# Finding the smallest score above the searched threshold for the last two top-k query blocks (DVE mask loop)

A Trainium2 kernel in raw Bass, reviewed for correctness before it was run.

## The reference

~~~python
import jax, jax.numpy as jnp
from jax import lax
import numpy as np
D_MODEL = 1024
BATCH = 1
SEQ = 1024
DEPTH = 1
CHUNK = 64
EPS = 1e-6
ROPE_THETA = 10000.0
GLA_HEADS = 4
GLA_DK = 64
GLA_DV = 128
GLA_GATE_RANK = 16
GLA_TAU = 16.0
DSA_HEADS = 4
DSA_HEAD_DIM = 128
IDX_HEADS = 4
IDX_DIM = 64
TOPK_MAX = 256
Q_BLOCK = 128
D_FF = 4 * D_MODEL
GLA_QK = GLA_HEADS * GLA_DK
GLA_V = GLA_HEADS * GLA_DV
DSA_Q = DSA_HEADS * DSA_HEAD_DIM
IDX_Q = IDX_HEADS * IDX_DIM
SPLITS = (GLA_QK, GLA_QK, GLA_V, GLA_GATE_RANK, GLA_V, DSA_Q, DSA_HEAD_DIM, DSA_HEAD_DIM, IDX_Q, IDX_DIM, IDX_HEADS)
D_IN = sum(SPLITS)
D_MIX = GLA_V + DSA_Q
kernel_name = 'hymba_gla_dsa_sandwich_block'
def rmsnorm(x, w):
    xf = x.astype(jnp.float32)
    y = xf * lax.rsqrt(jnp.mean(xf * xf, axis=-1, keepdims=True) + EPS)
    return (y * w.astype(jnp.float32)).astype(x.dtype)
def layernorm(x, w, b):
    xf = x.astype(jnp.float32)
    mu = jnp.mean(xf, axis=-1, keepdims=True)
    var = jnp.mean(jnp.square(xf - mu), axis=-1, keepdims=True)
    y = (xf - mu) * lax.rsqrt(var + EPS)
    return (y * w.astype(jnp.float32) + b.astype(jnp.float32)).astype(x.dtype)
def rope(x, pos):
    d = x.shape[-1]
    inv = ROPE_THETA ** (-jnp.arange(0, d, 2, dtype=jnp.float32) / d)
    ang = pos.astype(jnp.float32)[:, None] * inv[None, :]
    cos = jnp.cos(ang)[None, :, None, :]
    sin = jnp.sin(ang)[None, :, None, :]
    x1, x2 = jnp.split(x.astype(jnp.float32), 2, axis=-1)
    out = jnp.concatenate([x1 * cos - x2 * sin, x2 * cos + x1 * sin], axis=-1)
    return out.astype(x.dtype)
def gla_mixer(q, k, v, g_log, r, norm_w):
    B, S = q.shape[0], q.shape[1]
    N = S // CHUNK
    def to_chunks(t, d):
        return t.astype(jnp.float32).reshape(B, N, CHUNK, GLA_HEADS, d).transpose(0, 3, 1, 2, 4)
    qc = to_chunks(q, GLA_DK) * (GLA_DK ** -0.5)
    kc = to_chunks(k, GLA_DK)
    vc = to_chunks(v, GLA_DV)
    gc = to_chunks(g_log, GLA_DK)
    bcum = jnp.cumsum(gc, axis=3)
    b_last = bcum[..., -1:, :]
    q_dec = qc * jnp.exp(bcum)
    k_inv = kc * jnp.exp(-bcum)
    k_end = kc * jnp.exp(b_last - bcum)
    causal = jnp.tril(jnp.ones((CHUNK, CHUNK), dtype=bool))
    attn = jnp.where(causal, jnp.einsum('bhnid,bhnjd->bhnij', q_dec, k_inv), 0.0)
    o_intra = jnp.einsum('bhnij,bhnjv->bhniv', attn, vc)
    u = jnp.einsum('bhnjd,bhnjv->nbhdv', k_end, vc)
    decay = jnp.exp(b_last[..., 0, :]).transpose(2, 0, 1, 3)
    def step(state, inp):
        dec, uc = inp
        return dec[..., None] * state + uc, state
    s0 = jnp.zeros(u.shape[1:], jnp.float32)
    _, s_in = lax.scan(step, s0, (decay, u))
    o_inter = jnp.einsum('bhnid,nbhdv->bhniv', q_dec, s_in)
    o = (o_intra + o_inter).transpose(0, 2, 3, 1, 4).reshape(B, S, GLA_HEADS, GLA_DV)
    o = rmsnorm(o, norm_w).reshape(B, S, GLA_V) * jax.nn.silu(r.astype(jnp.float32))
    return o
def dsa_mixer(q, k, v, qi, ki, wi):
    B, S = q.shape[0], q.shape[1]
    n_sel = min(TOPK_MAX, S // 4)
    nb = S // Q_BLOCK
    key_chunk = jnp.arange(S) // CHUNK
    kf = ki.astype(jnp.float32)
    def blocks(t):
        return t.reshape((B, nb, Q_BLOCK) + t.shape[2:]).swapaxes(0, 1)
    def one_block(args):
        qb, qib, wib, qchunk = args
        allowed = key_chunk[None, :] <= qchunk[:, None]
        idx_logits = jnp.einsum('bqhd,bsd->bqhs', qib.astype(jnp.float32), kf)
        score = jnp.einsum('bqh,bqhs->bqs', wib.astype(jnp.float32), jax.nn.relu(idx_logits))
        score = jnp.where(allowed[None], score, -jnp.inf)
        _, sel = lax.top_k(score, n_sel)
        valid = key_chunk[sel] <= qchunk[None, :, None]
        k_sel = jax.vmap(lambda kb, ib: kb[ib])(k, sel)
        v_sel = jax.vmap(lambda vb, ib: vb[ib])(v, sel)
        logits = jnp.einsum('bqhd,bqkd->bqhk', qb.astype(jnp.float32), k_sel.astype(jnp.float32)) * (DSA_HEAD_DIM ** -0.5)
        logits = jnp.where(valid[:, :, None, :], logits, -jnp.inf)
        p = jax.nn.softmax(logits, axis=-1)
        return jnp.einsum('bqhk,bqkd->bqhd', p, v_sel.astype(jnp.float32))
    out = lax.map(one_block, (blocks(q), blocks(qi), blocks(wi), key_chunk.reshape(nb, Q_BLOCK)))
    return out.swapaxes(0, 1).reshape(B, S, DSA_Q)
def setup_inputs(seed: int = 0) -> dict:
    key = jax.random.key(seed)
    ks = jax.random.split(key, 16)
    f32 = jnp.float32
    def gain(k, shape):
        return 1.0 + 0.02 * jax.random.normal(k, shape, f32)
    return {
        'x': jax.random.normal(ks[0], (BATCH, SEQ, D_MODEL), f32),
        'norm_mix_pre': gain(ks[1], (DEPTH, D_MODEL)),
        'w_in': jax.random.normal(ks[2], (DEPTH, D_MODEL, D_IN), f32) * D_MODEL ** -0.5,
        'gla_gate_w2': jax.random.normal(ks[3], (DEPTH, GLA_GATE_RANK, GLA_QK), f32) * GLA_GATE_RANK ** -0.5,
        'gla_gate_b': 0.1 * jax.random.normal(ks[4], (DEPTH, GLA_QK), f32),
        'gla_norm_w': gain(ks[5], (DEPTH, GLA_DV)),
        'idx_k_norm_w': gain(ks[6], (DEPTH, IDX_DIM)),
        'idx_k_norm_b': 0.02 * jax.random.normal(ks[7], (DEPTH, IDX_DIM), f32),
        'w_out': jax.random.normal(ks[8], (DEPTH, D_MIX, D_MODEL), f32) * D_MIX ** -0.5,
        'norm_mix_post': gain(ks[9], (DEPTH, D_MODEL)),
        'norm_ffn_pre': gain(ks[10], (DEPTH, D_MODEL)),
        'w_ff1': jax.random.normal(ks[11], (DEPTH, D_MODEL, D_FF), f32) * D_MODEL ** -0.5,
        'w_ff2': jax.random.normal(ks[12], (DEPTH, D_FF, D_MODEL), f32) * D_FF ** -0.5,
        'norm_ffn_post': gain(ks[13], (DEPTH, D_MODEL)),
    }
def reference(x, norm_mix_pre, w_in, gla_gate_w2, gla_gate_b, gla_norm_w, idx_k_norm_w, idx_k_norm_b,
              w_out, norm_mix_post, norm_ffn_pre, w_ff1, w_ff2, norm_ffn_post):
    B, S = x.shape[0], x.shape[1]
    pos = jnp.arange(S)
    offsets = [int(o) for o in np.cumsum(SPLITS)[:-1]]
    for l in range(DEPTH):
        h = rmsnorm(x, norm_mix_pre[l])
        proj = h @ w_in[l]
        (g_q, g_k, g_v, g_lr, g_r, d_q, d_k, d_v, i_q, i_k, i_w) = jnp.split(proj, offsets, axis=-1)
        g_log = jax.nn.log_sigmoid((g_lr @ gla_gate_w2[l] + gla_gate_b[l]).astype(jnp.float32)) / GLA_TAU
        gla_out = gla_mixer(g_q.reshape(B, S, GLA_HEADS, GLA_DK), g_k.reshape(B, S, GLA_HEADS, GLA_DK), g_v,
                            g_log.reshape(B, S, GLA_HEADS, GLA_DK), g_r, gla_norm_w[l])
        d_q = rope(d_q.reshape(B, S, DSA_HEADS, DSA_HEAD_DIM), pos)
        d_k = rope(d_k[:, :, None, :], pos)[:, :, 0, :]
        i_q = rope(i_q.reshape(B, S, IDX_HEADS, IDX_DIM), pos)
        i_k = rope(layernorm(i_k, idx_k_norm_w[l], idx_k_norm_b[l])[:, :, None, :], pos)[:, :, 0, :]
        i_w = i_w * (IDX_HEADS ** -0.5 * IDX_DIM ** -0.5)
        dsa_out = dsa_mixer(d_q, d_k, d_v, i_q, i_k, i_w)
        mixed = jnp.concatenate([gla_out, dsa_out], axis=-1).astype(x.dtype) @ w_out[l]
        x = x + rmsnorm(mixed, norm_mix_post[l])
        hf = rmsnorm(x, norm_ffn_pre[l]) @ w_ff1[l]
        ff = jnp.square(jax.nn.relu(hf)) @ w_ff2[l]
        x = x + rmsnorm(ff, norm_ffn_post[l])
    return x
_drawn_inputs = setup_inputs
def setup_inputs(seed=0):
    import zlib
    import numpy as np
    out = dict(_drawn_inputs(seed))
    spreads = {}
    factors = {'gla_norm_w': 3.386,
     'idx_k_norm_w': 200.0,
     'idx_k_norm_b': 200.0,
     'norm_mix_post': 10.294,
     'norm_ffn_pre': 43.38,
     'norm_ffn_post': 54.207}
    for name, (base, spread) in spreads.items():
        noise = np.random.default_rng([zlib.crc32(name.encode()), seed]).standard_normal(out[name].shape)
        drawn = base * np.exp(spread * noise) if base else spread * noise
        out[name] = __import__('jax').numpy.asarray(drawn.astype(out[name].dtype))
    for name, factor in factors.items():
        out[name] = (out[name] * factor).astype(out[name].dtype)
    return out
~~~

## The kernel before

This version passed the check below.

Parts that the change does not touch are left out, as marked.

~~~python
from contextlib import ExitStack
import numpy as np
import concourse.bass as bass
from concourse import mybir
F32 = mybir.dt.float32
F32R = mybir.dt.float32r
BF16 = mybir.dt.bfloat16
I32 = mybir.dt.int32
U8 = mybir.dt.uint8
I8 = mybir.dt.int8
ALU = mybir.AluOpType
ACT = mybir.ActivationFunctionType
AX = mybir.AxisListType
P = 128
S = 1024
D = 1024
ST = S // P
KT = D // P
HALF = 512
EPS = 1e-6
CHUNK = 64
GLA_HEADS, GLA_DK, GLA_DV, GATE_RANK, GLA_TAU = 4, 64, 128, 16, 16.0
DSA_HEADS, DSA_DIM = 4, 128
IDX_HEADS, IDX_DIM = 4, 64
TOPK = min(256, S // 4)
D_FF = 4 * D
ROPE_THETA = 10000.0
SPLITS = (256, 256, 512, 16, 512, 512, 128, 128, 256, 64, 4)
(OFF_GQ, OFF_GK, OFF_GV, OFF_GLR, OFF_GR, OFF_DQ, OFF_DK, OFF_DV, OFF_IQ, OFF_IK, OFF_IW) = (
    int(o) for o in np.cumsum((0,) + SPLITS[:-1]))
SMALL = 128 + IDX_DIM + IDX_HEADS
KEY_BITS = 31
NEG_BIG = -1.0e30
LOWEST = -3.4028234663852886e38
U_IQ, U_SMALL, U_GLR, U_DQ, U_DK, U_GV, U_GQ, U_GK, U_GR, U_OUT, U_FFN = (
    0, 2, 4, 5, 9, 10, 14, 16, 18, 22, 30)
RING_A = 6
RING_B = 8
UNITS_PER_GROUP = 8
GROUPS = D_FF // (4 * P)
def rope_rows(dim, heads_per_tile):
    inv = np.power(10000.0, (-np.arange(0, dim, 2, dtype=np.float32) / np.float32(dim)).astype(np.float64)).astype(np.float32)
    ang = (np.arange(S, dtype=np.float32)[:, None] * inv[None, :]).astype(np.float64)
    cos, sin = np.cos(ang).astype(np.float32), np.sin(ang).astype(np.float32)
    cos2 = np.concatenate([cos, cos], 1)
    sin2 = np.concatenate([-sin, sin], 1)
    return (np.ascontiguousarray(np.tile(cos2.T, (heads_per_tile, 1))),
            np.ascontiguousarray(np.tile(sin2.T, (heads_per_tile, 1))), cos2, sin2)
def shape_constants():
# ... lines 50 to 52 left out
    return {
# ... lines 54 to 56 left out
        "bit_f": np.ascontiguousarray(np.tile(bit[:KEY_BITS], (P, 1))),
        "bit_next": np.ascontiguousarray(np.tile(bit[1:].astype(np.int32), (P, 1))),
    }
def hybrid_block(nc, t_in, out):
# ... lines 61 to 66 left out
    qk_raw = nc.dram_tensor("qk_raw", (5, P, S), F32, kind="Internal").ap()
    gv_raw = nc.dram_tensor("gv_raw", (S, 512), F32, kind="Internal").ap()
    gr_silu = nc.dram_tensor("gr_silu", (S, 512), F32, kind="Internal").ap()
    x1_d = nc.dram_tensor("x1_d", (S, D), F32, kind="Internal").ap()
    base = ExitStack()
    with base:
        used = set()
        def sb_in(stack):
            def sb(name, shape, dtype=F32):
                assert name not in used
                used.add(name)
                return stack.enter_context(nc.sbuf_tensor(name, shape, dtype))
            return sb
        def sem(name):
            return base.enter_context(nc.semaphore(name))
        sb = sb_in(base)
        ps = base.enter_context(nc.psum_tensor("ps", [P, 8, HALF], F32))
# ... lines 84 to 89 left out
        STAT_A, STAT_R, STAT_M, STAT_X, STAT_F = 0, 8, 16, 24, 32
# ... lines 91 to 101 left out
        decay = sb("decay", [P, 2, 16])
        key = sb("key", [P, 6], I32)
        reject = sb("reject", [P, 6], I32)
        zero_key = sb("zero_key", [P, 6], I32)
        above = sb("above", [P, 2])
        short = sb("short", [P, 2], I32)
        count = sb("count", [P, 6])
        need = sb("need", [P, 8])
        bit_f = sb("bit_f_sb", [P, KEY_BITS])
        bit_next = sb("bit_next_sb", [P, KEY_BITS], I32)
        junk8 = sb("junk8", [P, 2304], U8)
        sign_junk = sb("sign_junk", [P, 2, S], I8)
        gate_mem = ExitStack()
# ... lines 115 to 187 left out
        op.enter_context(nc.sbuf_tensor("ring_a_hold", [P, RING_A * 2048], F32))
# ... lines 189 to 225 left out
        STEPS = [("iq",), ("small",), ("glr",), ("gates",), ("dqk", 0), ("ikt",), ("dqk", 1),
                 ("scores",), ("dqk", 2), ("dqk", 3), ("dqk", 4), ("gv",), ("gq", 0), ("gq", 1),
                 ("gk", 0), ("gk", 1), ("gr",), ("kend",)]
        SO = [0, 128]
# ... lines 230 to 232 left out
        PIECES = [(b, c, min(HALF, (b + 1) * P - c)) for b in range(2, 8) for c in range(0, (b + 1) * P, HALF)]
# ... lines 234 to 243 left out
        FFN_RAW_BASE = [raw_landed(U_FFN - 2)[1], raw_landed(U_FFN - 1)[1]]
# ... lines 245 to 248 left out
        STORES = 2 * 5 + ST
        PT_JOBS = sum(b + 1 for b in range(ST))
        AUX_BEFORE_SCORES = 4 + 2
        LAST_PROJ_JOB, PROJ_BEFORE_GQ, jobs = {}, None, 0
        FIRST_PROJ_JOB = {}
        for step in STEPS:
# ... lines 255 to 258 left out
            elif step[0] in ("glr", "dqk", "gq", "gk"):
                if step == ("gq", 0):
                    PROJ_BEFORE_GQ = jobs
# ... lines 262 to 270 left out
        HI_AT_JOB = {u: max(FIRST_PROJ_JOB[u] - 6, LAST_PROJ_JOB.get(u - RING_A, 0)) for u in range(2, U_OUT)}
# ... lines 272 to 398 left out
        def _(pe):
# ... lines 400 to 562 left out
            def dsa_logits(b):
                pe.wait_ge(q["roped"], b + 1)
                w = (b + 1) * P
                for h in range(DSA_HEADS):
# ... lines 567 to 569 left out
                    for c in range(0, w, HALF):
                        cw = min(HALF, w - c)
                        m = pe.matmul(ps[:, 2 * (j % 2) + c // HALF, 0:cw], qk_in[:, b % 2, h, :], k_t[:, c:c + cw],
                                      start=True, stop=True)
# ... lines 574 to 659 left out
        def _(act):
# ... lines 661 to 681 left out
            for s in range(ST):
                act.wait_ge(x_sem[s % 3], 16 * (s // 3 + 1))
                if s:
                    act.wait_ge(q["stats_done"], s)
                sum_squares(junk8[:, 0:2 * D].bitcast(BF16), x_in[:, s % 3, :], stat[:, STAT_A + s:STAT_A + s + 1],
                            D ** -0.5).then_inc(q["stats_done"], 1)
                if s:
# ... lines 689 to 933 left out
        def _(pool):
# ... lines 935 to 939 left out
            def rsqrt(dst, src, width=1):
                link(pool.tensor_scalar(src, src, EPS, None, ALU.add))
                return pool.tensor_tensor(dst, src, half_neg[:, 0:width], ALU.pow)
            def split(u):
# ... lines 944 to 954 left out
            pool.wait_ge(q["small_loaded"], 80)
            pool.tensor_scalar(gate_nb[:], gate_b[:], -1.0, None, ALU.mult).then_inc(q["pool_init"], 1)
            for b in range(2):
                link(pool.memset(scores[:, SO[b]:SO[b + 1]], 0.0))
# ... lines 959 to 965 left out
            for u in range(5, U_GQ):
                if u == 5:
                    pool.wait_ge(q["rstd_step"], 1)
                    link(pool.tensor_scalar(ik_stat[:, 2, :], ik_stat[:, 1, :], 1.0 / IDX_DIM, EPS, ALU.mult, ALU.add))
                    pool.tensor_tensor(ik_stat[:, 3, :], ik_stat[:, 2, :], half_neg[:], ALU.pow).then_inc(q["rstd_step"], 1)
                split(u)
# ... lines 972 to 975 left out
                i = pool.tensor_tensor(k_end[:, t, :].rearrange("p (c i) -> p c i", i=CHUNK), c3,
                                       c3[:, :, CHUNK - 1:CHUNK].to_broadcast([P, S // CHUNK, CHUNK]), ALU.subtract)
                if t == 0:
                    link(i)
            i.then_inc(q["gate_step"], 1)
            u = U_GQ
            for i in range(8):
                while u < U_OUT and HI_AT_JOB[u] <= PROJ_BEFORE_GQ + i:
                    split(u)
                    u += 1
                is_k, t, hh = i // 4, (i // 2) % 2, i % 2
                sl = slice(hh * HALF, (hh + 1) * HALF)
                if i == 0:
                    pool.wait_ge(q["gate_exp"], 7)
                pool.wait_ge(q["proj_evac"], PROJ_BEFORE_GQ + i + 1)
                g = stage[:, i % 2, :]
                if is_k:
                    pool.tensor_tensor(k_inv[:, t, sl], k_inv[:, t, sl], g, ALU.mult)
                    pool.tensor_tensor(k_end[:, t, sl], k_end[:, t, sl], g, ALU.mult).then_inc(q["kq_pool"], 1)
                else:
                    pool.tensor_tensor(q_dec[:, t, sl], q_dec[:, t, sl], g, ALU.mult).then_inc(q["kq_pool"], 1)
            for u in range(u, U_OUT):
                split(u)
            for s in range(ST):
                e = s % 2
                pool.wait_ge(q["silu_ln"], s + 1)
                pool.tensor_tensor(gr_relu[:, e, :], gr_relu[:, e, :], gr_ln[:, e, :], ALU.add).then_inc(q["silu_sum"], 1)
                g3 = gr_in[:, e, :].rearrange("p (h v) -> p h v", h=4)
                link(pool.tensor_tensor(g3, g3, gla_w[:].rearrange("p (o v) -> p o v", o=1).to_broadcast([P, 4, GLA_DV]),
                                        ALU.mult))
                pool.wait_ge(q["silu_exp"], s + 1)
                pool.tensor_tensor(gr_in[:, e, :], gr_in[:, e, :], gr_relu[:, e, :], ALU.mult).then_inc(q["silu_ready"], 1)
            pool.wait_ge(q["kq_pool"], 8)
            for a in (q_bd, attn_m):
                link(pool.memset(a[:], 0.0))
            def gla_q(b):
                if b >= 2:
                    pool.wait_ge(q["o_ready"], b - 1)
                for r in range(2):
                    rows = slice(64 * r, 64 * r + 64)
                    i = pool.tensor_copy(q_bd[rows, b % 2].rearrange("p (t h) i -> p t h i", t=2)[:, :, r, :],
                                         q_dec[rows, :, b * P:(b + 1) * P])
                    if r == 0:
                        link(i)
                i.then_inc(q["qbd_ready"], 1)
                pool.wait_ge(q["qbd_ready"], b + 1)
            gla_q(0)
            for b in range(ST):
                if b + 1 < ST:
                    gla_q(b + 1)
                pool.wait_ge(q["attn_evac"], b + 1)
                pool.affine_select(out=attn_m[:, b % 2], in_=attn_m[:, b % 2], compare_op=ALU.is_ge, fill=0.0, base=0,
                                   pattern=[[0, 4], [1, P]], channel_multiplier=-1).then_inc(q["attn_masked"], 1)
                pool.wait_ge(q["g_sq"], b + 1)
                gs = g_ms[:, b % 2, :]
                link(pool.tensor_scalar(gs, gs, 1.0 / GLA_DV, EPS, ALU.mult, ALU.add))
                pool.tensor_tensor(gs, gs, half_neg[:, 0:4], ALU.pow).then_inc(q["g_rstd"], 1)
                if b < 6:
                    split(U_OUT + b)
            for b in range(ST):
                pool.wait_ge([q["rope_in0"], q["rope_in1"]][b % 2], 80 * (b // 2 + 1))
                cs = [cs_d[:, b % 2, i, :].rearrange("p (o s) -> p o s", o=1).to_broadcast([P, 5, P]) for i in range(2)]
                a, c = qk_in[:, b % 2], qk_sw[:, b % 2]
                pool.tensor_tensor(a, a, cs[0], ALU.mult)
                link(pool.tensor_tensor(c, c, cs[1], ALU.mult))
                link(pool.tensor_tensor(a, a, c, ALU.add))
                pool.tensor_copy(k_t[:, b * P:(b + 1) * P], a[:, 4, :]).then_inc(q["roped"], 1)
            split(U_OUT + 6)
            split(U_OUT + 7)
            for s in range(ST + 1):
                if s < ST:
                    pool.wait_ge(q["stats_done"], ST + 2 * s + (s == 0))
                    rsqrt(stat[:, STAT_M + s:STAT_M + s + 1], stat[:, STAT_M + s:STAT_M + s + 1]).then_inc(q["rstd_ready"], 1)
                if s >= 1:
                    pool.wait_ge(q["stats_done"], ST + 2 * s + 1 if s < ST else 3 * ST)
                    rsqrt(stat[:, STAT_X + s - 1:STAT_X + s], stat[:, STAT_X + s - 1:STAT_X + s]).then_inc(q["rstd_ready"], 1)
            def split_ffn(g):
                for j in range(UNITS_PER_GROUP):
                    pool.wait_ge(q["w_hi"], g * UNITS_PER_GROUP + (U_FFN + j + 1))
                    pool.tensor_tensor(ff_lo[:, j, :], raw[:, j % 2, :], ff_hi[:, j, :].bitcast(F32),
                                       ALU.subtract).then_inc(q["weights_split"], 1)
            with pool.Fori(0, GROUPS) as g:
                split_ffn(g)
            for s in range(ST):
                pool.wait_ge(q["stats_done"], 3 * ST + s + 1)
                rsqrt(stat[:, STAT_F + s:STAT_F + s + 1], stat[:, STAT_F + s:STAT_F + s + 1]).then_inc(q["f_rstd"], 1)
        @block.vector
        def _(dve):
            seq = [0]
            n_lo = [0]
            def link(ins):
                seq[0] += 1
                ins.then_inc(q["dve_chain"], 1)
                dve.wait_ge(q["dve_chain"], seq[0])
            def lo_of(k0, b, bank):
                dve.wait_ge(q["hi_done"], n_lo[0] + 1)
                sl = slice(b * P, (b + 1) * P)
                dve.tensor_tensor(act_lo[:, k0:k0 + 4, sl], ps[:, bank, :].rearrange("p (k n) -> p k n", k=4),
                                  act_hi[:, k0:k0 + 4, sl].bitcast(F32), ALU.subtract).then_inc(q["lo_done"], 1)
                n_lo[0] += 1
            dve.wait_ge(q["consts_loaded"], 32)
            for s in range(ST + 1):
                if s < ST:
                    dve.wait_ge(q["rstd_ready"], s + 1)
                    if s >= 2:
                        dve.wait_ge(q["turn_ready"], 2 * (s - 1))
                    dve.scalar_tensor_tensor(out=x_nrm[:, s % 2, :], in0=x_in[:, s % 3, :],
                                             scalar=stat[:, STAT_R + s:STAT_R + s + 1], in1=w_pre[:],
                                             op0=ALU.mult, op1=ALU.mult).then_inc(q["xn_ready"], 1)
                if s >= 1:
                    for hh in range(2):
                        j = 2 * (s - 1) + hh
                        lo_of(4 * hh, s - 1, j % 4)
            dve.wait_ge(q["tables_i"], 96)
            dve.wait_ge(q["proj_evac"], 4 + ST)
            ik = ikw[:, :, 0:IDX_DIM]
            def per_row(i):
                return ik_stat[:, i, :].rearrange("p (s o) -> p s o", o=1).to_broadcast([P, ST, IDX_DIM])
            def per_col(w):
                return w[:].rearrange("p (o d) -> p o d", o=1).to_broadcast([P, ST, IDX_DIM])
            dve.tensor_scalar(iw[:], ikw[:, :, IDX_DIM:], float(IDX_HEADS ** -0.5 * IDX_DIM ** -0.5), None, ALU.mult)
            link(dve.tensor_reduce(ik_stat[:, 0, :], ik, AX.X, ALU.add))
            link(dve.tensor_scalar(ik_stat[:, 0, :], ik_stat[:, 0, :], 1.0 / IDX_DIM, None, ALU.mult))
            link(dve.tensor_tensor(ik_c[:], ik, per_row(0), ALU.subtract))
            link(dve.tensor_tensor(ik_q[:], ik_c[:], ik_c[:], ALU.mult))
            dve.tensor_reduce(ik_stat[:, 1, :], ik_q[:], AX.X, ALU.add).then_inc(q["rstd_step"], 1)
            dve.wait_ge(q["rstd_step"], 2)
            link(dve.tensor_tensor(ik_c[:], ik_c[:], per_row(3), ALU.mult))
            link(dve.tensor_tensor(ik_c[:], ik_c[:], per_col(ik_w), ALU.mult))
            link(dve.tensor_tensor(ik_c[:], ik_c[:], per_col(ik_b), ALU.add))
            link(dve.tensor_tensor(ik_q[:], ik_c[:], cos_k[:], ALU.mult))
            swap = [ik_c[:, :, 32:64], ik_c[:, :, 0:32]]
            for r in range(2):
                i = dve.tensor_tensor(sin_k[:, :, 32 * r:32 * r + 32], swap[r], sin_k[:, :, 32 * r:32 * r + 32], ALU.mult)
            link(i)
            for r in range(2):
                i = dve.tensor_tensor(ik_dup[:, :, r, :], ik_q[:], sin_k[:], ALU.add)
            i.then_inc(q["ik_ready"], 1)
            dve.wait_ge(q["iq_swapped"], 64)
            for t in range(2):
                dve.tensor_tensor(iq_sw[:, t, :], iq_sw[:, t, :], sin_i[:], ALU.mult)
                i = dve.tensor_tensor(iq[:, t, :], iq[:, t, :], cos_i[:], ALU.mult)
            link(i)
            dve.tensor_tensor(iq[:], iq[:], iq_sw[:], ALU.add).then_inc(q["ik_ready"], 1)
            dve.wait_ge(q["pool_init"], 2)
            for t in range(2):
                for hh in range(2):
                    i = 2 * t + hh
                    dve.wait_ge(q["gate_parts"], i + 1)
                    c = cum[:, t, hh * HALF:(hh + 1) * HALF]
                    dve.tensor_tensor(c, c, gate_l[:, i % 2, :], ALU.add).then_inc(q["gate_sum"], 1)
                dve.wait_ge(q["gate_sum"], 2 * t + 2)
                dve.tensor_tensor_scan(cum[:, t, :], restart[:], cum[:, t, :], 0.0, ALU.mult, ALU.add).then_inc(q["cum_ready"], 1)
            j = 0
            for b, c, w in PIECES:
                dst = scores[:, SO[b] + c:SO[b] + c + w]
                for h in range(IDX_HEADS):
                    dve.wait_ge(q["aux_evac"], AUX_BEFORE_SCORES + j + 1)
                    if h == 0:
                        dve.tensor_scalar(dst, relu_s[:, j % 4, 0:w], iw[:, b, 0:1], None, ALU.mult).then_inc(q["score_done"], 1)
                    else:
                        dve.wait_ge(q["score_done"], j)
                        dve.scalar_tensor_tensor(out=dst, in0=relu_s[:, j % 4, 0:w], scalar=iw[:, b, h:h + 1], in1=dst,
                                                 op0=ALU.mult, op1=ALU.add).then_inc(q["score_done"], 1)
                    j += 1
            dve.wait_ge(q["score_done"], j)
            for b in range(2, ST):
                dve.memset(scores[0:64, SO[b] + (b + 1) * P - 64:SO[b] + (b + 1) * P], LOWEST)
            dve.memset(zero_key[:], 0)
            link(dve.memset(scores[:, SO[7] - P:SO[7]], LOWEST))
            def count_dve():
                for b in range(2, 6):
                    thr = key[:, b - 2:b - 1].bitcast(F32)
                    w = (b + 1) * P
                    i = dve.tensor_scalar(junk8[:, SO[b] - SO[2]:SO[b] - SO[2] + w], scores[:, SO[b]:SO[b] + w], thr, None, ALU.is_ge, ALU.add,
                                          accum_out=count[:, b - 2:b - 1])
                return i
            def search_step(i, bit, flip):
                count_dve().then_inc(q["counted"], 1)
                dve.wait_ge(q["counted"], i + 1)
                dve.tensor_scalar(reject[:, 0:4], count[:, 0:4], float(TOPK), bit, ALU.is_lt, ALU.mult)
                dve.wait_ge(q["counted_act"], i + 1)
                dve.tensor_scalar(reject[:, 4:6], count[:, 4:6], float(S - 2 * TOPK), bit, ALU.is_gt,
                                  ALU.mult).then_inc(q["rejected"], 1)
                dve.wait_ge(q["rejected"], i + 1)
                flip().then_inc(q["key_ready"], 1)
                dve.wait_ge(q["key_ready"], i + 2)
            dve.tensor_copy(key[:], zero_key[:]).then_inc(q["key_ready"], 1)
            dve.wait_ge(q["key_ready"], 1)
            search_step(0, -1.0, lambda: dve.tensor_scalar(key[:], reject[:], 1 << (KEY_BITS - 1), None, ALU.bitwise_xor))
            with dve.Fori(0, KEY_BITS) as i:
                search_step(i + 1, bit_f[:, bass.ds(i, 1)],
                            lambda: dve.scalar_tensor_tensor(out=key[:], in0=reject[:], scalar=bit_next[:, bass.ds(i, 1)],
                                                             in1=key[:], op0=ALU.bitwise_xor, op1=ALU.bitwise_xor))
            for b in range(2, ST):
                w = (b + 1) * P
                sc = scores[:, SO[b]:SO[b] + w]
                thr = key[:, b - 2:b - 1].bitcast(F32)
                ties, run = mask_ties[:, 0:w], mask_run[:, 0:w]
                if b >= 6:
                    link(dve.tensor_scalar(junk8[:, 0:w], sc, thr, None, ALU.is_gt, ALU.add,
                                           accum_out=count[:, b - 2:b - 1]))
                    link(dve.tensor_scalar(ties, sc, thr, -LOWEST * 0.75, ALU.is_le, ALU.mult))
                    link(dve.tensor_tensor_reduce(run, ties, sc, 1.0, -LOWEST, ALU.add, ALU.min, above[:, b - 6:b - 5]))
                    link(dve.tensor_scalar(short[:, b - 6:b - 5], count[:, b - 2:b - 1], float(TOPK), None, ALU.is_ge))
                    link(dve.copy_predicated(key[:, b - 2:b - 1], short[:, b - 6:b - 5], above[:, b - 6:b - 5].bitcast(I32)))
                link(dve.tensor_scalar(junk8[:, 0:w], sc, thr, None, ALU.is_gt, ALU.add, accum_out=count[:, b - 2:b - 1]))
                dve.tensor_scalar(ties, sc, thr, None, ALU.is_equal)
                link(dve.tensor_scalar(need[:, b - 2:b - 1], count[:, b - 2:b - 1], -1.0, float(TOPK), ALU.mult, ALU.add))
                link(dve.tensor_tensor_scan(run, ties, ties, 0.0, ALU.add, ALU.max))
                link(dve.scalar_tensor_tensor(out=ties, in0=run, scalar=need[:, b - 2:b - 1], in1=ties,
                                              op0=ALU.is_le, op1=ALU.mult))
                link(dve.scalar_tensor_tensor(out=ties, in0=sc, scalar=thr, in1=ties, op0=ALU.is_gt, op1=ALU.add))
                dve.tensor_scalar(sc, ties, 1.0, -NEG_BIG, ALU.subtract, ALU.mult).then_inc(q["mask_ready"], 1)
            dve.wait_ge(q["mask_ready"], 6)
            def gla_states(b):
                dve.wait_ge(q["u_ready"], b + 1)
                for c in range(2):
                    m = 2 * b + c
                    if m >= 1:
                        dve.wait_ge(q["state_ready"], 2 * m)
                    if m >= 3 and c == 1:
                        dve.wait_ge(q["o_ready"], (m - 3) // 2 + 1)
                    for t in range(2):
                        dve.scalar_tensor_tensor(out=state[:, (m + 1) % 4, t, :], in0=state[:, m % 4, t, :],
                                                 scalar=decay[:, t, m:m + 1], in1=ps[:, 2 + c, t * P:(t + 1) * P],
                                                 op0=ALU.mult, op1=ALU.add).then_inc(q["state_ready"], 1)
            def gla_out(b):
                dve.wait_ge(q["g_rstd"], b + 1)
                dve.wait_ge([q["gv_loaded0"], q["gv_loaded1"]][b % 2], 32 * (b // 2 + 1))
                if b >= 2:
                    dve.wait_ge(q["turn_ready"], 2 * ST + b - 1)
                for h in range(4):
                    hs = slice(h * P, (h + 1) * P)
                    i = dve.scalar_tensor_tensor(out=o_gla[:, b % 2, hs], in0=ps[:, 4 + b % 2, hs],
                                                 scalar=g_ms[:, b % 2, h:h + 1], in1=gr[:, b % 2, hs],
                                                 op0=ALU.mult, op1=ALU.mult)
                i.then_inc(q["og_ready"], 1)
            dve.wait_ge(q["gate_exp"], 7)
            link(dve.memset(state[:, 0], 0.0))
            gla_states(0)
            for b in range(ST):
                if b + 1 < ST:
                    gla_states(b + 1)
                gla_out(b)
                if b >= 1:
                    lo_of(0, b - 1, 6 + (b - 1) % 2)
            lo_of(0, ST - 1, 6 + (ST - 1) % 2)
            n_log = [0]
            def dsa_mask(b):
                w = (b + 1) * P
                for h in range(DSA_HEADS):
                    j = n_log[0]
                    dve.wait_ge(q["logit_ready"], j + 1)
                    if b >= 2 and h == 0:
                        dve.wait_ge(q["dsa_out"], b - 1)
                    bank = 2 * (j % 2)
                    src = ps[:, bank:bank + 2, :].rearrange("p a b -> p (a b)")[:, 0:w]
                    link(dve.tensor_tensor_reduce(prob[:, b % 2, h, 0:w], src, scores[:, SO[b]:SO[b] + w], 1.0, LOWEST,
                                                  ALU.add, ALU.max, p_max[:, b, h:h + 1]))
                    dve.tensor_scalar(p_bias[:, b, h:h + 1], p_max[:, b, h:h + 1], -(DSA_DIM ** -0.5), None,
                                      ALU.mult).then_inc(q["masked"], 1)
                    n_log[0] += 1
            def dsa_norm(b):
                w = (b + 1) * P
                for h in range(DSA_HEADS):
                    dve.wait_ge(q["exp_done"], 4 * b + h + 1)
                    link(dve.reciprocal(p_inv[:, b, h:h + 1], p_sum[:, b, h:h + 1]))
                    row = prob[:, b % 2, h, 0:w]
                    dve.tensor_scalar(row, row, p_inv[:, b, h:h + 1], None, ALU.mult).then_inc(q["p_norm"], 1)
            dsa_mask(0)
            dsa_norm(0)
            for b in range(ST):
                if b + 1 < ST:
                    dsa_mask(b + 1)
                    dsa_norm(b + 1)
                lo_of(4, b, 6 + b % 2)
            dve.wait_ge(q["consts2"], 32)
            def post(s):
                dve.wait_ge(q["rstd_ready"], ST + 2 * s + (s == 0))
                m = mixed[:, s, :]
                link(dve.scalar_tensor_tensor(out=m, in0=m, scalar=stat[:, STAT_M + s:STAT_M + s + 1], in1=w_post[:],
                                              op0=ALU.mult, op1=ALU.mult))
                dve.wait_ge([q["x_res0"], q["x_res1"]][s % 2], 16 * (s // 2 + 1))
                if s >= 2:
                    dve.wait_ge(q["x1_norm"], s - 1)
                    dve.wait_ge(x1_out[s % 2], 16 * (s // 2))
                dve.tensor_tensor(x1[:, s % 2, :], m, x_res[:, s % 2, :], ALU.add).then_inc(q["x1_ready"], 1)
            def pre_ffn(s):
                dve.wait_ge(q["rstd_ready"], ST + 2 * s + 3 if s < ST - 1 else 3 * ST)
                if s >= 2:
                    dve.wait_ge(q["turn_ready"], 3 * ST + 2 * (s - 1))
                dve.scalar_tensor_tensor(out=x1n[:, s % 2, :], in0=x1[:, s % 2, :], scalar=stat[:, STAT_X + s:STAT_X + s + 1],
                                         in1=w_fpre[:], op0=ALU.mult, op1=ALU.mult).then_inc(q["x1_norm"], 1)
            for s in range(ST + 2):
                if s < ST:
                    post(s)
                if 1 <= s <= ST:
                    pre_ffn(s - 1)
                if s >= 2:
                    for hh in range(2):
                        lo_of(4 * hh, s - 2, 4 + (2 * (s - 2) + hh) % 4)
            def lo_sq(g):
                for i in range(8):
                    dve.wait_ge(q["h_hi_done"], g * 8 + (i + 1))
                    r = h_act[:, i % 2, :]
                    dst = (slice(None), i // 2, slice((i % 2) * HALF, (i % 2 + 1) * HALF))
                    dve.tensor_tensor(r, r, r, ALU.mult).then_inc(q["raw_sq"], 1)
                    dve.wait_ge(q["raw_sq"], g * 8 + (i + 1))
                    dve.tensor_tensor(h_lo[dst], r, h_hi[dst].bitcast(F32), ALU.subtract).then_inc(q["h_lo_done"], 1)
            def add_up(g, i, first):
                s, dh = i // 2, i % 2
                a = acc[:, s, dh * HALF:(dh + 1) * HALF]
                dve.wait_ge(q["s2_ready"], g * 16 + (i + 1))
                if first:
                    dve.tensor_copy(a, ps[:, 4 + i % 4, :]).then_inc(q["acc_done"], 1)
                else:
                    dve.tensor_tensor(a, ps[:, 4 + i % 4, :], a, ALU.add).then_inc(q["acc_done"], 1)
            def group(g, first):
                lo_sq(g)
                for i in range(16):
                    add_up(g, i, first)
            for o in x1_out:
                dve.wait_ge(o, 16 * ST // 2)
            group(0, True)
            with dve.Fori(1, GROUPS - 1) as g:
                group(g, False)
            g = GROUPS - 1
            lo_sq(g)
            dve.wait_ge(q["consts2"], 48)
            for s in range(ST + 1):
                if s < ST:
                    add_up(g, 2 * s, False)
                    add_up(g, 2 * s + 1, False)
                if s >= 1:
                    r = s - 1
                    a = acc[:, r, :]
                    dve.wait_ge(q["f_rstd"], r + 1)
                    link(dve.scalar_tensor_tensor(out=a, in0=a, scalar=stat[:, STAT_F + r:STAT_F + r + 1], in1=w_fpost[:],
                                                  op0=ALU.mult, op1=ALU.mult))
                    dve.wait_ge([q["x1_back0"], q["x1_back1"]][r % 2], 16 * (r // 2 + 1))
                    dve.tensor_tensor(a, a, x1_in[:, r % 2, :], ALU.add).then_inc(q["y_ready"], 1)
_INS = ["x", "norm_mix_pre", "w_in", "gla_gate_w2", "gla_gate_b", "gla_norm_w", "idx_k_norm_w", "idx_k_norm_b",
        "w_out", "norm_mix_post", "norm_ffn_pre", "w_ff1", "w_ff2", "norm_ffn_post"]
def kernel(**inputs):
    import numpy as _np
    import concourse.bacc as _bacc
    from concourse import mybir as _mybir
    from concourse.bass_utils import run_bass_kernel_spmd as _run
    nc = _bacc.Bacc("TRN2", target_bir_lowering=False, num_devices=1, dynamic_dma_scratch_size=1024)
    arrays, t_in = {}, {}
    for name, a in [(n, inputs[n]) for n in _INS] + list(shape_constants().items()):
        a = _np.ascontiguousarray(a)
        arrays[f"in_{name}_dram"] = a
        t_in[name] = nc.dram_tensor(f"in_{name}_dram", a.shape, _mybir.dt.from_np(a.dtype), kind="ExternalInput").ap()
    out = nc.dram_tensor("out_0_dram", (1, S, D), _mybir.dt.from_np(_np.dtype("float32")), kind="ExternalOutput").ap()
    hybrid_block(nc, t_in, out)
    r = _run(nc, [arrays], core_ids=[0])
    return r.results[0]["out_0_dram"]
~~~

## The change

For query blocks 6 and 7, where the sign-sum search on ACT can stop just below the true cut-off, the code replaces the sum-with-sentinel trick by an explicit select. It fills `run` with the largest finite float, writes the `sc > thr` predicate as int32 into `ties` while counting it, copies the passing scores over `run`, and takes a minimum along the row. The result is the exact smallest score above the threshold. Masked entries can no longer enter the minimum, and `key` is then replaced under `short` as before.

~~~diff
--- before.py
+++ after.py
@@ -1172,12 +1172,13 @@
                 sc = scores[:, SO[b]:SO[b] + w]
                 thr = key[:, b - 2:b - 1].bitcast(F32)
                 ties, run = mask_ties[:, 0:w], mask_run[:, 0:w]
                 if b >= 6:
-                    link(dve.tensor_scalar(junk8[:, 0:w], sc, thr, None, ALU.is_gt, ALU.add,
+                    dve.memset(run, -LOWEST)
+                    link(dve.tensor_scalar(ties.bitcast(I32), sc, thr, None, ALU.is_gt, ALU.add,
                                            accum_out=count[:, b - 2:b - 1]))
-                    link(dve.tensor_scalar(ties, sc, thr, -LOWEST * 0.75, ALU.is_le, ALU.mult))
-                    link(dve.tensor_tensor_reduce(run, ties, sc, 1.0, -LOWEST, ALU.add, ALU.min, above[:, b - 6:b - 5]))
+                    link(dve.copy_predicated(run, ties.bitcast(I32), sc))
+                    link(dve.tensor_reduce(above[:, b - 6:b - 5], run, AX.X, ALU.min))
                     link(dve.tensor_scalar(short[:, b - 6:b - 5], count[:, b - 2:b - 1], float(TOPK), None, ALU.is_ge))
                     link(dve.copy_predicated(key[:, b - 2:b - 1], short[:, b - 6:b - 5], above[:, b - 6:b - 5].bitcast(I32)))
                 link(dve.tensor_scalar(junk8[:, 0:w], sc, thr, None, ALU.is_gt, ALU.add, accum_out=count[:, b - 2:b - 1]))
                 dve.tensor_scalar(ties, sc, thr, None, ALU.is_equal)
~~~

## The check

The check is the build for the chip, then a run in the instruction-level simulator with its race detector on. The run must end, and the outputs must be finite and agree with the reference within bounds. The ways it can end:

A. it passes
B. a data race: two accesses to the same memory (SBUF, PSUM or DRAM) that nothing orders, a PSUM bank conflict among them
C. a semaphore race: a wait that different increments can meet, or an increment or clear that is not ordered with a wait and can change what the wait sees
D. deadlock or hang: instructions wait on each other for ever, whether the build finds the cycle, the simulator stops, or the run times out
E. NaN or inf turns up in an output or on the way
F. wrong values: finite, but they differ from the reference by more than the check allows
G. a read of memory that was never written or still holds another tile's data, or an access out of bounds
H. the build refuses the kernel: no space, an operand or instruction that the hardware rules do not allow, or a check of the builder such as low-precision accumulation
I. the chip stops the program with an error

## The review, before the run

**Semaphore counts.** The `b >= 6` branch still holds five `link` calls, and `link` numbers itself through `seq`, so `dve_chain` waits match increments. `mask_ready` still gets one increment per block, six in all. No new cross-engine semaphore appears.

**RAW inside the branch.**
- `dve.memset(run, -LOWEST)` is not linked. The next instruction is, and its wait covers the memset by in-order completion. The old code relies on the same pattern with the unlinked `is_equal` before `link(... need ...)`.
- The predicate and `count` are linked before `copy_predicated` and `short` read them.
- `run` is linked before `tensor_reduce`, and `above` is linked before the final `copy_predicated`. All safe.

**`run` reuse across blocks.** The last reader of `run` in block b-1 is the linked `scalar_tensor_tensor(out=ties, in0=run, ...)`, so the memset is ordered after it.

**`ties` reuse across blocks.** This place deserves the least trust. Block b-1 ends with `dve.tensor_scalar(sc, ties, 1.0, -NEG_BIG, ALU.subtract, ALU.mult).then_inc(q["mask_ready"], 1)`. It reads `ties[:, 0:b*128]`, and nothing waits on its `mask_ready` increment until `dve.wait_ge(q["mask_ready"], 6)` after the loop.

- Formerly the next block opened with a linked write to `junk8`. Waiting for that write proved the read of `ties` complete before anything wrote `ties`.
- Now block 6 issues memset(`run`), with no wait, and then `tensor_scalar(ties.bitcast(I32), ...)`, which writes `mask_ties[:, 0:896]`. Block 5's read of columns 0..767 has no wait between it and that write.
- The `link` on the new write waits after it, so it does not protect it.
- The same happens from block 6 (read 0..895) to block 7 (write 0..1023). Blocks 2 to 5 still open with the `junk8` count and stay safe.

Whether this matters depends on how the detector treats same-engine WAR. The kernel suggests that program order alone does not count:
- `count_dve` gives its four blocks disjoint `junk8` ranges (384+512+640+768 = 2304).
- `sign_junk` has two planes.
- ACT waits on its own `stats_done` before rewriting `junk8`.
- `post` waits on DVE's own `x1_norm` before overwriting `x1`.

No unordered same-engine overlap is visible elsewhere. On silicon the DVE would probably read before the later write, but a happens-before detector would see an unordered read and write of the same bytes.

**Types and operands.**
- An int32 comparison result used as a predicate already exists in `short`. `accum_out` stays fp32, so the Trainium skill's DVE scalar-operand page, which says accumulator reads reject int32, is not violated.
- `copy_predicated(run, mask, sc)` has fp32 output and data with an integer mask. `tensor_reduce(..., AX.X, ALU.min)` to `[P, 1]` has a legal shape.
- The bitcast keeps its width if `mask_ties` is fp32. Its declaration is not shown, but its use with scores and sentinels suggests it.

**Initialisation.** `run` is fully filled before the predicated copy. Integer 0/1 left in `ties` is overwritten by `is_equal` before any fp32 read.

**Numerics.** Masked entries equal `LOWEST`, fail `is_gt`, and leave `run` at the maximum. The old sum turned them into about -0.25·FLT_MAX, which could win the minimum, so the new value is better. With no score above `thr`, `count` is 0 and `short` blocks the copy.

**Deadlock.** All waits follow their increments in program order on DVE, so there is none.

Chances: A 0.29, B 0.60, C 0.01, D 0.01, E 0.01, F 0.03, G 0.01, H 0.03, I 0.01.

Forecast: B

## The result

The version failed with a data race.

~~~text
RaceCondition: Single-core race (core 0)
WRITE(gr) without proper synchronization with prior op READ(gr) which is DVE instruction #350, but this WRITE is only synchronized with DVE instructions through #349.
Prior Instruction I-5909 : DVE TensorScalarPtr wait:S[dve_chain]>=31 out=[dt.float32@scores_set+1920:[[4736, 128], [1, 768]]] in=[dt.float32@gr_set:[[1024, 128], [1, 768]], 1, 1000000000000000000000000000000] op0=AluOpType.subtract reverse0=False op1=AluOpType.mult reverse1=False apply_transpose=False is_tensor_scalar_addr=False is_scalar_tensor_tensor=False is_tensor_tensor_scan=False negate_second_output=False  update:S[mask_ready]++1
Current Instruction I-5911 : DVE TensorScalarPtr out=[dt.int32@gr_set:[[1024, 128], [1, 896]], dt.float32@count_set+4:[[6, 128], [1, 1]]] in=[dt.float32@scores_set+2688:[[4736, 128], [1, 896]], dt.float32@key_set+4:[[6, 128], [1, 1]]] op0=AluOpType.is_gt reverse0=False op1=AluOpType.add reverse1=False apply_transpose=False is_tensor_scalar_addr=False is_scalar_tensor_tensor=False is_tensor_tensor_scan=False negate_second_output=False  update:S[dve_chain]++1
~~~

## The repair

A later version passed the same check. Against the failing version:

~~~diff
--- before.py
+++ after.py
@@ -1167,18 +1167,19 @@
                 search_step(i + 1, bit_f[:, bass.ds(i, 1)],
                             lambda: dve.scalar_tensor_tensor(out=key[:], in0=reject[:], scalar=bit_next[:, bass.ds(i, 1)],
                                                              in1=key[:], op0=ALU.bitwise_xor, op1=ALU.bitwise_xor))
             for b in range(2, ST):
                 w = (b + 1) * P
                 sc = scores[:, SO[b]:SO[b] + w]
                 thr = key[:, b - 2:b - 1].bitcast(F32)
                 ties, run = mask_ties[:, 0:w], mask_run[:, 0:w]
                 if b >= 6:
+                    dve.wait_ge(q["mask_ready"], b - 2)
                     dve.memset(run, -LOWEST)
                     link(dve.tensor_scalar(ties.bitcast(I32), sc, thr, None, ALU.is_gt, ALU.add,
                                            accum_out=count[:, b - 2:b - 1]))
                     link(dve.copy_predicated(run, ties.bitcast(I32), sc))
                     link(dve.tensor_reduce(above[:, b - 6:b - 5], run, AX.X, ALU.min))
                     link(dve.tensor_scalar(short[:, b - 6:b - 5], count[:, b - 2:b - 1], float(TOPK), None, ALU.is_ge))
                     link(dve.copy_predicated(key[:, b - 2:b - 1], short[:, b - 6:b - 5], above[:, b - 6:b - 5].bitcast(I32)))
                 link(dve.tensor_scalar(junk8[:, 0:w], sc, thr, None, ALU.is_gt, ALU.add, accum_out=count[:, b - 2:b - 1]))
                 dve.tensor_scalar(ties, sc, thr, None, ALU.is_equal)
~~~

## Why

**The lines.** Each trip of the mask loop ends with `dve.tensor_scalar(sc, ties, 1.0, -NEG_BIG, ALU.subtract, ALU.mult).then_inc(q["mask_ready"], 1)`. This reads `ties`. It is not passed to `link`, and DVE next waits on `mask_ready` only after the loop, with `dve.wait_ge(q["mask_ready"], 6)`.

The changed branch then writes the same buffer with its second instruction: `link(dve.tensor_scalar(ties.bitcast(I32), sc, thr, None, ALU.is_gt, ALU.add, ...`. `link` waits after the instruction it wraps, so it does nothing for this write against earlier reads. The memset in front of it is not linked and carries no wait.

**Matching the message to trips.**
- With `SO` growing by `(b + 1) * P`, `SO[5]` is 1920 and `SO[6]` is 2688.
- The prior instruction writes `scores_set+1920` over 768 columns, so it is the last instruction of trip b=5.
- The current one reads `scores_set+2688` over 896 columns and writes int32, so it is the predicate of trip b=6.
- Both touch `gr_set` with a row of 1024 elements. That is where `mask_ties` lies, which is why the tool says `gr`.

**The semaphore value.** DVE passes ten links in the index-key and index-query section and one on the memset before the search. Trips b=2 to b=5 make five links each. The total is 31, which is the `wait:S[dve_chain]>=31` on I-5909.

That wait proves everything up to the last linked `scalar_tensor_tensor` complete. It does not prove I-5909 itself. The tool says so: the write is "only synchronized with DVE instructions through #349", and the read is #350.

**Why the version before passed.** Its b=6 trip opened with a linked count into `junk8`. The wait for that later instruction also established that b=5's final read was finished before `ties` was rewritten. Trips 3 to 5 still open that way. The change redirected the predicate from `junk8` to `ties`, so the write came before the wait that used to protect it.

By the code, b=7 has the same gap against b=6. The message shows only the first pair.

**The repair.** It adds one line, `dve.wait_ge(q["mask_ready"], b - 2)`, before the memset.
- At b=6 it waits for 4, the increments of trips 2, 3, 4 and 5.
- At b=7 it waits for 5.

Each value is reached only when the previous trip's final read of `ties` has completed. This is a real ordering of the read before the write, not a way of hiding it from the checker. The later version passed the same check.

The repair left the memset, both `copy_predicated` calls, `tensor_reduce` and the int32 predicate as they were, and that version passed, so none of them is wrong in itself; the fault is that the predicate write lacked a wait before it. The memset of `run` did not need the wait, because the last reader of `run` in the previous trip is linked. The wait only has to come before the predicate write.

**Not settled.** No run shows b=7 failing by itself. No run shows the wait placed between the memset and the predicate write; by the code it would serve as well (not run).

## On a chip

Harm on a chip is not shown. The Trainium skill's page "VectorE: DVE Perf Modes" reports stale data for an unsynchronised same-engine read after a write, whereas here a read is followed by a later write on an in-order queue, a case it does not measure. The run shows only the race detector objecting.

## The review in hindsight

The review named the fault and chose the right letter. The deciding step was to follow `ties` across trips instead of only inside the branch: it noted that the trip ends with an unlinked read, that "Formerly the next block opened with a linked write to `junk8`", and that the new write now comes first. Its remark that `link` "waits after it, so it does not protect it" is exactly the gap between #349 and #350.

It also gave the column ranges, 0..767 read in block 5 against a write of `mask_ties[:, 0:896]` in block 6, and these agree with the 768 and 896 in the message.

Its main open question was whether program order on one engine satisfies the detector. It leaned towards no from the code's own habits: disjoint `junk8` ranges, self-waits on `stats_done`, and the wait on `x1_norm`. The run confirmed that reading.

Its safe lines held as well. The memset, the predicated copy, the types and the numerics are unchanged in the version that passed.

## What to carry to other kernels

When a change redirects an instruction's output to another buffer, find that buffer's last reader in the previous loop trip and the wait that proves the read complete. A wait placed after the new write cannot order it against an earlier read, and in this run the race detector did not accept program order on DVE in its place. An early linked write to a scratch buffer may have been the only thing ordering a later reuse, so check what else depended on it before moving it.
